# A change to a kernel

A Trainium2 kernel in Tile. Each change is traced through the code before it is run; then its result is given, and at the end why.

## The inputs

From the reference program:

~~~python
D_MODEL = 1024
BATCH = 1
SEQ = 256
DEPTH = 1
N_HEADS_A = 8
N_KV_HEADS_A = 2
HEAD_DIM_A = 64
IDX_HEADS = 8
IDX_DIM = 64
TOPK_MAX = 256
Q_BLOCK = 128
CONV_CH = 512
CONV_WIDTH = 31
N_MEM = 256
MEM_HEADS = 4
MEM_HEAD_DIM = 128
N_BRANCHES = 3
N_GROUPS = 4
EXPERTS_PER_GROUP = 8
N_EXPERTS = N_GROUPS * EXPERTS_PER_GROUP
TOP_K_INNER = 2
D_FF_EXPERT = 256
ROPE_THETA = 10000.0
EPS = 1e-6
SPLIT_SIZES = (
    N_HEADS_A * HEAD_DIM_A,
    N_KV_HEADS_A * HEAD_DIM_A,
    N_KV_HEADS_A * HEAD_DIM_A,
    IDX_HEADS * IDX_DIM,
    IDX_DIM,
    IDX_HEADS,
    2 * CONV_CH,
    MEM_HEADS * MEM_HEAD_DIM,
    N_BRANCHES * D_MODEL,
)
IN_COLS = sum(SPLIT_SIZES)
DEPTH_2 = 2
HEAD_DIM = 64
MIX_WIDTH = D_MODEL
ATT_Q_HEADS = (MIX_WIDTH // 2) // HEAD_DIM
ATT_KV_HEADS = 2
ATT_GROUP = ATT_Q_HEADS // ATT_KV_HEADS
ATT_WIDTH = ATT_Q_HEADS * HEAD_DIM
ATT_KV_WIDTH = ATT_KV_HEADS * HEAD_DIM
WINDOW = 128
BLOCK = 128
RWKV_HEADS = (MIX_WIDTH // 4) // HEAD_DIM
N_MOD = 9
def setup_inputs(seed=0):
    out = dict(first_inputs(seed))
    for name, value in second_inputs(seed + 1).items():
        if name != "x":
            out[name + "_2"] = value
    return out
def setup_inputs(seed=0):
    import zlib
    import numpy as np
    out = dict(_drawn_inputs(seed))
    spreads = {}
    factors = {'b_gate': 8.0,
     'ln_b': 4.933,
     'g_mem': 3.443,
     'g_qm': 8.0,
     'g_km': 3.572,
     'b_re': 8.0,
     'att_q_gain_2': 7.604,
     'att_k_gain_2': 7.569,
     'att_sinks_2': 12.271,
     'rwkv_w_w2_2': 8.0,
     'rwkv_a0_2': 3.63,
     'rwkv_a_w2_2': 4.054,
     'rwkv_k_k_2': 2.67,
     'rwkv_gn_w_2': 3.482,
     'rwkv_gn_b_2': 21.868}
    for name, (base, spread) in spreads.items():
        noise = np.random.default_rng([zlib.crc32(name.encode()), seed]).standard_normal(out[name].shape)
        drawn = base * np.exp(spread * noise) if base else spread * noise
        out[name] = __import__('jax').numpy.asarray(drawn.astype(out[name].dtype))
    for name, factor in factors.items():
        out[name] = (out[name] * factor).astype(out[name].dtype)
    return out
~~~

## The kernel

This version passes the check below. Parts that the changes do not touch are left out, as marked.

~~~python
import math
from contextlib import ExitStack, contextmanager
import numpy as np
import concourse.bacc as bacc
import concourse.bass as bass
import concourse.tile as tile
from concourse import mybir
from concourse.bass_utils import run_bass_kernel_spmd
F32 = mybir.dt.float32
F32R = mybir.dt.float32r
I32 = mybir.dt.int32
AF = mybir.ActivationFunctionType
ALU = mybir.AluOpType
AX = mybir.AxisListType
PSUM = bass.MemoryType.PSUM
P = 128
D = 1024
KT = D // P
S = 256
NT = S // P
DFF = 2816
FT = DFF // P
EPS = 1e-6
GN_EPS = 64e-5
NEG = -1e30
GONE = -3e38
CAP = 32
CHUNK = 2048
BEHIND = 2000
TAPS = 1000
AHEAD = 300
B1P = 4
MXP = 1
NX = 4
LEAD = 2
AM = 1
ADA = 5
LATE = 0
AP = (0, 2)
MEM_SCALE = 128 ** -0.5
def _offsets(spec):
    off, at = {}, 0
    for name, n in spec:
        off[name] = (at, n)
        at += n
    return off, at
PV_SPEC = [("ones", 1), ("g_mix", 8), ("ident", 128), ("g_mem", 8), ("g_ffn", 8), ("b_gate", 24), ("conv_w", 124), ("conv_b", 4),
           ("ln_g", 4), ("ln_b", 4), ("c", 8)]
for _l in range(2):
    PV_SPEC += [(f"b_ada{_l}", 72), (f"g_ffn1{_l}", 8), (f"g_mix{_l}", 8), (f"g_ffn2{_l}", 8),
                (f"conv_w{_l}", 6), (f"mu{_l}", 8), (f"a0{_l}", 2), (f"k_k{_l}", 2), (f"k_a{_l}", 2),
                (f"r_k{_l}", 2), (f"gn_w{_l}", 2), (f"gn_b{_l}", 2)]
PV_OFF, PV_N = _offsets(PV_SPEC)
PV0 = 9
BV_SPEC = [("g_qa", 64), ("g_k3", 192), ("g_qm", 128), ("g_km", 128), ("b_r", 36)]
for _l in range(2):
    BV_SPEC += [(f"sinks{_l}", 8), (f"q_gain{_l}", 64), (f"k_gain{_l}", 64)]
BV_OFF, BV_N = _offsets(BV_SPEC)
CS_SPEC = [("rope", 256), ("bias", 512), ("tri", 256), ("blk", 128),
           ("iota", 32)]
CS_OFF, CS_N = _offsets(CS_SPEC)
def _constants():
    c = np.zeros((P, CS_N), np.float32)
    def put(name, a):
        o, n = CS_OFF[name]
        c[:, o : o + n] = np.asarray(a, np.float32).reshape(P, n)
# ... lines 67 to 81 left out
def _level_masks():
    p = np.arange(P)
    lv = []
    for l in range(7):
        s, t = p[:, None] >> l, p[None, :] >> l
        lv.append(((s >> 1) == (t >> 1)) & (s % 2 == 0) & (t % 2 == 1))
    return np.concatenate(lv, axis=1).astype(np.float32)
class Stream:
    def __init__(self, K, name, parts=1):
        self.parts = parts
        self.K, self.ap, self.at, self.live = K, K.aps[name], 0, None
    def raw(self):
        n = self.ap.shape[-1]
        t = self.K.wraw.tile([P, CHUNK], F32, tag="w", name=f"w{self.K.uid()}")
        for c in range(0, n, n // self.parts):
            self.K.nc.sync.dma_start(t[:, c : c + n // self.parts], self.ap[self.at][:, c : c + n // self.parts])
        self.parts = 1
        self.at += 1
        return t
    def split(self):
        n = self.ap.shape[-1]
        w = self.raw()
        out = []
        half = n // 2
        self.K.fill(1)
        for i in range(2):
            out.append(self.K.split(w[:, i * half : (i + 1) * half], half))
        return out
    def tiles(self):
        while True:
            for hi, lo in self.split():
                for j in range(hi.shape[-1] // P):
                    yield hi[:, j * P : (j + 1) * P], lo[:, j * P : (j + 1) * P]
class Kern:
    def __init__(self, ctx, tc, aps):
        self.ctx, self.tc, self.nc, self.aps = ctx, tc, tc.nc, aps
        self.n = 0
        self.filler = None
        self.px, self.bank = "", "pb"
        self.pool_split, self.nsplit = 0, 0
        self.bufs = {"sq": 2, "nt": 2, "adap": 1, "pa": 3, "pb": 1}
        nc = self.nc
        pool = lambda name, bufs, **k: ctx.enter_context(tc.tile_pool(name=name, bufs=bufs, **k))
        self.const = pool("const", 1)
        self.wraw = pool("wraw", 5)
        self.wsp = pool("wsp", 3)
        self.xp = pool("xp", 1)
        self.hp = pool("hp", 2)
        self.small = pool("small", 3)
        self.pmm = pool("pmm", 3, space=PSUM)
        self.paux = pool("paux", 4, space=PSUM)
        cs = self.const.tile([P, CS_N], F32, name="cs")
        pv = self.const.tile([P, PV_N], F32, name="pv")
        bv = self.const.tile([P, BV_N], F32, name="bv")
        nc.scalar.dma_start(pv[:, :PV0], aps["pv"][:, :PV0])
        self.cs_t, self.pv_t, self.bv_t = cs, pv, bv
        self.ident = self.PV("ident")
        self.ones = self.PV("ones")
        self.mod = [self.const.tile([P, 72], F32, name=f"mod{l}") for l in range(2)]
        self.ada_s = [Stream(self, f"w_ada{l}") for l in range(2)]
        self.mhalf = self.const.tile([P, 8], F32, name="mhalf")
        nc.gpsimd.memset(self.mhalf, -0.5)
    def uid(self):
        self.n += 1
        return self.n
    def C(self, name):
        o, n = CS_OFF[name]
        return self.cs_t[:, o : o + n]
    def PV(self, name):
        o, n = PV_OFF[name]
        return self.pv_t[:, o : o + n]
    def BV(self, name):
        o, n = BV_OFF[name]
        return self.bv_t[:, o : o + n]
    @contextmanager
    def on(self, name, bank):
        old = self.px, self.bank
        self.px, self.bank = name, bank
        yield
        self.px, self.bank = old
    def T(self, pool, shape, tag, dt=F32):
        if tag in ("g1", "g2", "b4", "ca", "cyt", "cy") or pool is self.small:
            tag = self.px + tag
        kw = {"bufs": self.bufs[tag]} if tag in self.bufs else {}
        return pool.tile(shape, dt, tag=tag, name=f"{tag}{self.uid()}", **kw)
    def S(self, n, tag="sm"):
        return self.T(self.small, [P, n], f"{tag}{n}")
    def mm(self):
        return self.T(self.pmm, [P, 512], "mm")
    def aux(self):
        return self.T(self.paux, [P, 512], self.bank)
    def split(self, w, n):
        hi = self.T(self.wsp, [P, CHUNK // 2], "wh", F32R)
        lo = self.T(self.wsp, [P, CHUNK // 2], "wl", F32R)
        self.nc.scalar.activation(hi[:, :n], w, AF.Copy)
        self.nsplit += 1
        eng = self.nc.gpsimd if self.pool_split and self.nsplit % self.pool_split == 0 else self.nc.vector
        eng.tensor_tensor(lo[:, :n], w, hi[:, :n].bitcast(F32), op=ALU.subtract)
        return hi[:, :n], lo[:, :n]
    def mm3(self, out, a, b, start, stop):
        nc = self.nc
        nc.tensor.matmul(out, a[0], b[0], start=start, stop=False)
        nc.tensor.matmul(out, a[0], b[1], start=False, stop=False)
        nc.tensor.matmul(out, a[1], b[0], start=False, stop=stop)
    def X(self):
        hi, lo = self.T(self.xp, [P, KT, S], "xh", F32R), self.T(self.xp, [P, KT, S], "xl", F32R)
        return [hi[:, k, :] for k in range(KT)], [lo[:, k, :] for k in range(KT)], (hi, lo)
    def fm(self, tiles, n, kts, X, consume, lead=False):
        for i in range(0, n, 2):
            if lead and i == 0:
# ... lines 192 to 202 left out
            consume(i, ps)
    def fm_raw(self, tiles, n, kts, X, consume):
        for i in range(0, n, 2):
            ps = [self.T(self.paux, [P, 512], "pa") if i % 4 == 0 else self.mm() for _ in range(2)]
            ps = [p[:, : S + 2] for p in ps]
            ws = [next(tiles) for _ in range(2 * kts)] if i < LEAD else None
            order = [(j, kt) for kt in range(kts) for j in range(2)] if ws else [(j, kt) for j in range(2) for kt in range(kts)]
            for j, kt in order:
                w = ws[j * kts + kt] if ws else next(tiles)
                self.mm3(ps[j], w, (X[0][kt], X[1][kt]), kt == 0, kt == kts - 1)
            consume(i, ps)
    def tm(self, stream, n, X, nchunk=2):
        ps = [self.mm()[:, :n] for _ in range(NT)]
        kt = 0
        for c in range(nchunk):
            for hi, lo in stream.split():
                for j in range(KT // nchunk // 2):
                    for tt in range(NT):
                        s = slice(tt * P, tt * P + P)
                        self.mm3(ps[tt], (X[0][kt][:, s], X[1][kt][:, s]),
                                 (hi[:, j * n : (j + 1) * n], lo[:, j * n : (j + 1) * n]), kt == 0, kt == KT - 1)
                    kt += 1
        return ps
    def rstd(self, ssq, n, scale, eps):
        t = self.S(n)
        r = self.S(n)
        self.nc.vector.tensor_scalar(t, ssq, scale, eps, op0=ALU.mult, op1=ALU.add)
        self.nc.gpsimd.tensor_tensor(r, t, self.mhalf[:, :n], op=ALU.pow)
        return r
    def tok_bc(self, r):
        ps = self.aux()[:, :S]
        for tt in range(NT):
            self.nc.tensor.matmul(ps[:, tt * P : tt * P + P], r[:, tt : tt + 1].to_broadcast([P, P]), self.ident,
                                  start=True, stop=True)
        return ps
    def tok_rstd(self, src, kts, scale, eps):
        ssq = [self.aux()[:, :1], self.mm()[:, :1]]
        with self.tc.high_priority(AHEAD):
            for kt in range(kts):
                sq = self.T(self.xp, [P, S], "sq")
                self.nc.scalar.activation(sq, src[:, kt, :], AF.Square)
                for tt in range(NT):
                    self.nc.tensor.matmul(ssq[tt], sq[:, tt * P : tt * P + P], self.ones,
                                          start=kt == 0, stop=kt == kts - 1)
        t = self.S(NT)
        r = self.S(NT)
        for tt in range(NT):
            self.nc.vector.tensor_scalar(t[:, tt : tt + 1], ssq[tt], scale, eps, op0=ALU.mult, op1=ALU.add)
        self.nc.gpsimd.tensor_tensor(r, t, self.mhalf[:, :NT], op=ALU.pow)
        return r
    def rms_stats(self, src, kts, scale, eps):
        return self.tok_bc(self.tok_rstd(src, kts, scale, eps))
    def scaled(self, sc, out, src, g, sh):
        nc = self.nc
        hi, lo = out
        with self.tc.high_priority(AHEAD):
            if sh is not None:
                s2 = sh.unsqueeze(2).to_broadcast([P, KT, 2])
                nc.scalar.copy(hi[:, :, S:], s2)
                nc.vector.tensor_sub(lo[:, :, S:], s2, hi[:, :, S:].bitcast(F32))
            for kt in range(KT):
                nc.scalar.activation(hi[:, kt, :S], src[:, kt, :], AF.Copy, scale=g[:, kt : kt + 1])
                nc.vector.scalar_tensor_tensor(lo[:, kt, :S], src[:, kt, :], g[:, kt : kt + 1], hi[:, kt, :S].bitcast(F32),
                                               op0=ALU.mult, op1=ALU.subtract)
        rb = self.T(sc, [P, S], "rb")
        nc.scalar.copy(rb, self.rms_stats(src, KT, 1.0 / D, EPS))
        return rb
    def norm(self, src, g, sh, X):
        nc = self.nc
        self.apply(src, g, sh, self.rms_stats(src, KT, 1.0 / D, EPS), X)
    def apply(self, src, g, sh, r, X):
        nc = self.nc
        for kt in range(KT):
            t = self.T(self.xp, [P, S], "nt")
            nc.vector.scalar_tensor_tensor(t, src[:, kt, :], g[:, kt : kt + 1], r, op0=ALU.mult, op1=ALU.mult)
            hi, lo = X[0][kt], X[1][kt]
            if sh is None:
                nc.scalar.activation(hi, t, AF.Copy)
                nc.vector.tensor_sub(lo, t, hi.bitcast(F32))
            else:
                s = sh[:, kt : kt + 1]
                nc.scalar.activation(hi, t, AF.Identity, bias=s, scale=1.0)
                nc.vector.scalar_tensor_tensor(lo, t, s, hi.bitcast(F32), op0=ALU.add, op1=ALU.subtract)
    def hilo(self, ps, hi, lo):
        self.nc.scalar.activation(hi, ps, AF.Copy)
        self.nc.vector.tensor_sub(lo, ps, hi.bitcast(F32))
    def rope_tables(self, pool, gain, heads, tag):
        nc = self.nc
        cg = self.T(pool, [P, NT, heads, 64], tag + "c")
        sg = self.T(pool, [P, NT, heads, 64], tag + "s")
        rope = self.C("rope").rearrange("p (t a b) -> p t a b", t=NT, a=4)
        g = gain.rearrange("p (h a b) -> p h a b", h=heads, a=2)
        for tt in range(NT):
            cv = cg[:, tt].rearrange("p h (a b) -> p h a b", a=2)
# ... lines 297 to 302 left out
        return cg, sg
    def rope(self, pool, src, cos, sin, heads, out):
        nc = self.nc
        t = self.T(pool, [P, heads, 64], "g2" if heads > 4 else "g1")
        nc.vector.tensor_tensor(out, src, cos, op=ALU.mult)
        nc.vector.tensor_tensor(t[:, :, 0:32], src[:, :, 32:64], sin[:, :, 0:32], op=ALU.mult)
        nc.vector.tensor_tensor(t[:, :, 32:64], src[:, :, 0:32], sin[:, :, 32:64], op=ALU.mult)
        nc.vector.tensor_add(out, out, t)
    def head_rms(self, pool, ps, heads, hd, out):
        nc = self.nc
        n = heads * hd
        sq = self.T(pool, [P, n], "g2")
        nc.scalar.activation(sq, ps, AF.Square)
        ssq = self.S(heads)
        nc.vector.reduce_sum(ssq, sq.rearrange("p (h d) -> p h d", h=heads), axis=AX.X)
        r = self.rstd(ssq, heads, 1.0 / hd, EPS)
        nc.vector.tensor_tensor(out, ps.rearrange("p (h d) -> p h d", h=heads),
                                r.unsqueeze(2).to_broadcast([P, heads, hd]), op=ALU.mult)
    def tposes(self, srcs):
        ps = self.aux()
        for i, s in enumerate(srcs):
            self.nc.tensor.transpose(ps[:, i * P : i * P + P], s, self.ident)
        return ps
    def pipe(self, units):
        live = []
        for u in units:
            next(u)
            live.append(u)
            if len(live) > 1:
                next(live.pop(0), None)
        for u in live:
            next(u, None)
    def softmax(self, s, sm, nkt, pT, t):
        nc = self.nc
        rc = self.S(2, "rc")
        nc.vector.reciprocal(rc, sm)
        nc.gpsimd.tensor_tensor(s, s, rc.unsqueeze(2).to_broadcast([P, 2, nkt * P]), op=ALU.mult)
        yield
        tp = self.tposes([s[:, a, kt * P : kt * P + P] for kt in range(nkt) for a in range(2)])
        tp = tp.rearrange("p (k a b) -> p k a b", k=2, a=2)
        for kt in range(nkt):
            nc.scalar.copy(pT[kt][:, :, t, :], tp[:, kt])
    def attention(self, pool, qT, kb, vtok, bias, sink, out_hi, out_lo):
        nc = self.nc
        def unit(tt, t, pT):
# ... lines 348 to 362 left out
            for a in range(2):
                nc.scalar.activation(s[:, a, :], s[:, a, :], AF.Exp, bias=nmx[:, a : a + 1], scale=1.0,
                                     accum_out=sm[:, a : a + 1])
            if sink is not None:
# ... lines 367 to 371 left out
            if t < 3:
                return
            po = self.aux()
            for kv in range(2):
                for kt in range(nkt):
                    nc.tensor.matmul(po[kv * 64 : kv * 64 + 64, :], vtok[:, kt, kv * 64 : kv * 64 + 64],
                                     pT[kt][:, kv].rearrange("p t q -> p (t q)"), start=kt == 0, stop=kt == nkt - 1)
            sl = slice(tt * P, tt * P + P)
            self.hilo(po.rearrange("p (t q) -> p t q", t=4), out_hi[:, :, sl], out_lo[:, :, sl])
        def units():
            for tt in range(NT):
                pT = [self.T(pool, [P, 2, 4, P], "b4") for _ in range(tt + 1)]
                for t in range(4):
                    yield unit(tt, t, pT)
        self.pipe(units())
    def block1(self):
        nc, aps = self.nc, self.aps
        with ExitStack() as es:
            self.bufs.update(dg1=3, dg2=3, db4=3, mg2=2, mb4=4, cg1=2, o8=4)
            sc = es.enter_context(self.tc.tile_pool(name="b1", bufs=1))
            o8 = lambda dt=F32: self.T(sc, [P, 2, 4, S], "o8", dt)
            xT = self.T(self.hp, [P, KT, S], "h")
            for q in range(2):
                nc.sync.dma_start(xT[:, 4 * q : 4 * q + 4, :], aps["xT"][:, 4 * q : 4 * q + 4, :])
            with self.tc.high_priority(-LATE):
                nc.scalar.dma_start(self.pv_t[:, PV0:], aps["pv"][:, PV0:])
                nc.scalar.dma_start(self.cs_t, aps["cs"])
                nc.scalar.dma_start(self.bv_t, aps["bv"])
            raw = [o8(F32R).rearrange("p a k s -> p (a k) s") for _ in range(2)]
            rb = self.scaled(sc, raw, xT, self.PV("g_mix"), None)
            raw = [[t[:, k, :] for k in range(KT)] for t in raw]
            X = self.X()
            self.apply(xT, self.PV("g_mix"), None, rb, X)
            self.ada_start()
            self.pool_split = B1P
            with self.on("c", "pb"):
                u = self.conv_glu(sc, raw, rb)
                mT = self.T(self.wraw, [P, KT, S], "w")
                nc.sync.dma_start(mT, aps["mT"])
                with self.tc.high_priority(-TAPS):
                    y = self.conv_taps(sc, u, self.T(self.hp, [P, KT, S], "h")[:, :4, :])
            with self.on("m", "pb"):
                hi, lo = (o8(F32R).rearrange("p a k s -> p (a k) s") for _ in range(2))
                M = [hi[:, k, :] for k in range(KT)], [lo[:, k, :] for k in range(KT)]
                with self.on("", "pb"):
                    self.norm(mT, self.PV("g_mem"), None, M)
            with self.on("d", "pa"):
                qiT, qaT, kba, kbi, va, wi = self.dsa_in(sc, X)
                oa = o8(F32R)
                bias = self.dsa_index(sc, qiT, kbi, wi)
                self.attention(sc, qaT, kba, va, bias, None, oa[:, 0], oa[:, 1])
            with self.on("m", "pb"):
                kmT, vm = self.memory_kv(sc, M)
                qmT = self.memory_q(sc, X)
            with self.on("c", "adap"):
                ob = o8(F32R)
                self.conv_norm(sc, y, ob)
            with self.on("m", "pb"):
                om = o8(F32R)
                self.memory_attention(sc, kmT, vm, qmT, om)
            self.pool_split = 0
            bg = self.half_vec(self.PV("b_gate"), 24)
            gm = o8().rearrange("p a k s -> p (a k) s")
            acc = self.T(self.hp, [P, KT, S], "h")
            gs, bs = Stream(self, "w_gt").tiles(), Stream(self, "w_br").tiles()
            def gate(b, dst):
                def f(i, ps):
                    for j in range(2):
                        col = b * KT + i + j
                        nc.scalar.activation(dst(i + j), ps[j], AF.Tanh, bias=bg[:, col : col + 1], scale=0.5)
                return f
            def mult(g, ps):
                nc.vector.scalar_tensor_tensor(g, g, 1.0, ps, op0=ALU.add, op1=ALU.mult)
            def branch_b(i, ps):
                for j in range(2):
                    mult(gm[:, i + j, :], ps[j])
            def branch_m(i, ps):
                for j in range(2):
                    mult(acc[:, i + j, :], ps[j])
                    nc.gpsimd.tensor_tensor(acc[:, i + j, :], acc[:, i + j, :], gm[:, i + j, :], op=ALU.add)
# ... lines 452 to 457 left out
                def branch_a(i, ps):
                    for j in range(2):
                        mult(th[j], ps[j])
                        nc.vector.tensor_add(acc[:, p + j, :], acc[:, p + j, :], th[j])
                self.fm(gs, 2, KT, X, lambda i, ps: gate(0, lambda n: th[n % 2])(p, ps))
                self.fm(bs, 2, 4, self.rows(oa), branch_a)
            M = self.X()
            for n in range(KT):
                self.hilo(acc[:, n, :], M[0][n], M[1][n])
            def resid(i, ps):
                for j in range(2):
                    h = xT[:, i + j, :]
                    nc.vector.scalar_tensor_tensor(h, ps[j], 0.5, h, op0=ALU.mult, op1=ALU.add)
            self.fm(Stream(self, "w_o").tiles(), KT, KT, M, resid)
            return xT
    def dsa_in(self, sc, X):
        nc = self.nc
        ka, sa = self.rope_tables(sc, self.BV("g_k3"), 3, "k3")
        qa_c, qa_s = self.rope_tables(sc, self.BV("g_qa"), 1, "qa")
        rope = self.C("rope").rearrange("p (t a b) -> p t a b", t=NT, a=2)
        kba = self.T(sc, [P, 2, S], "kba")
        kbi = self.T(sc, [P, 2, S], "kbi")
        nc.gpsimd.memset(kba, 0.0)
        nc.gpsimd.memset(kbi, 0.0)
        va = self.T(sc, [P, NT, P], "va")
        wi = self.T(sc, [P, NT, 8], "wi")
        ps = self.tm(Stream(self, "w_ka"), 328, X)
        for tt in range(NT):
            sl = slice(tt * P, tt * P + P)
            nc.scalar.copy(va[:, tt, :], ps[tt][:, 192:320])
            nc.vector.tensor_scalar_mul(wi[:, tt, :], ps[tt][:, 320:328], 64 ** -0.5 * 8 ** -0.5)
            kn = self.T(sc, [P, 3, 64], "g1")
            self.head_rms(sc, ps[tt][:, :192], 3, 64, kn)
            kr = self.T(sc, [P, 4, 64], "g1")
            self.rope(sc, kn, ka[:, tt], sa[:, tt], 3, kr[:, 0:3, :])
            nc.vector.tensor_copy(kr[:, 3, :], kr[:, 2, :])
            krf = kr.rearrange("p h d -> p (h d)")
            tp = self.tposes([krf[:, :P], krf[:, P:]])
            for i, kb in enumerate((kba, kbi)):
                nc.scalar.copy(kb[0:64, 0, sl], tp[0:64, i * P : i * P + P])
                nc.scalar.copy(kb[64:128, 1, sl], tp[64:128, i * P : i * P + P])
        def heads_q(stream, norm):
            ps = self.tm(stream, 512, X)
            qT = self.T(sc, [P, 4, S], "b4")
            for tt in range(NT):
                qr = self.T(sc, [P, 8, 64], "g2")
                if norm:
                    qn = self.T(sc, [P, 8, 64], "g2")
                    self.head_rms(sc, ps[tt], 8, 64, qn)
                    c = qa_c[:, tt].to_broadcast([P, 8, 64])
                    s = qa_s[:, tt].to_broadcast([P, 8, 64])
                else:
                    qn = ps[tt].rearrange("p (h d) -> p h d", h=8)
                    c = rope[:, tt, 0:1].to_broadcast([P, 8, 64])
                    s = rope[:, tt, 1:2].to_broadcast([P, 8, 64])
                self.rope(sc, qn, c, s, 8, qr)
                qf = qr.rearrange("p h d -> p (h d)")
                tp = self.tposes([qf[:, t * P : t * P + P] for t in range(4)])
                nc.scalar.copy(qT[:, :, tt * P : tt * P + P], tp.rearrange("p (t q) -> p t q", t=4))
            return qT
        qiT = heads_q(Stream(self, "w_qi"), False)
        qaT = heads_q(Stream(self, "w_qa"), True)
        return qiT, qaT, kba, kbi, va, wi
# ... lines 521 to 547 left out
    def half_vec(self, v, n):
        t = self.T(self.small, [P, n], f"hv{n}")
        self.nc.vector.tensor_scalar_mul(t, v, 0.5)
        return t
    def rows(self, o):
        return [o[:, 0, k, :] for k in range(4)], [o[:, 1, k, :] for k in range(4)]
    def mem_heads(self, sc, ps, tt, out, gain):
        nc = self.nc
        n = self.T(sc, [P, 4, P], "g2")
        self.head_rms(sc, ps, 4, P, n)
        if gain is not None:
            nc.gpsimd.tensor_tensor(n, n, gain.unsqueeze(1).to_broadcast([P, 4, P]), op=ALU.mult)
        tp = self.tposes([n[:, h, :] for h in range(4)])
        nc.scalar.copy(out[:, :, tt * P : tt * P + P], tp.rearrange("p (h q) -> p h q", h=4))
# ... lines 562 to 567 left out
        ps = self.tm(Stream(self, "w_km"), 512, M)
        for tt in range(NT):
            self.mem_heads(sc, ps[tt], tt, kT, gg)
        ps = self.tm(Stream(self, "w_vm"), 512, M)
# ... lines 572 to 574 left out
    def memory_q(self, sc, X):
        ps = self.tm(Stream(self, "w_qm"), 512, X)
        qT = self.T(sc, [P, 4, S], "b4")
        for tt in range(NT):
            self.mem_heads(sc, ps[tt], tt, qT, None)
        return qT
    def memory_attention(self, sc, kT, vt, qT, o):
# ... lines 582 to 605 left out
        def units():
            for h2 in range(2):
                p = self.T(sc, [P, NT, 2, NT, P], "b4")
                for tt in range(NT):
                    yield unit(h2, tt, [p[:, kt] for kt in range(NT)])
        self.pipe(units())
    def conv_glu(self, sc, X, rb):
        nc = self.nc
        pad = 30
        u = self.T(sc, [P, 4, pad + S], "cu")
        nc.gpsimd.memset(u[:, :, :pad], 0.0)
        def glu(i, ps):
            t = self.T(self.xp, [P, S], "nt")
            a = u[:, i // 2, pad:]
            nc.vector.tensor_mul(t, ps[1], rb)
            nc.vector.tensor_mul(a, ps[0], rb)
            nc.scalar.activation(t, t, AF.Tanh, scale=0.5)
            nc.vector.scalar_tensor_tensor(a, t, 1.0, a, op0=ALU.add, op1=ALU.mult)
        self.fm(Stream(self, "w_cv", 2).tiles(), 8, KT, X, glu, lead=True)
        return u
    def conv_taps(self, sc, u, y):
        nc = self.nc
        cw = self.PV("conv_w").rearrange("p (c j) -> p c j", c=4)
        for c in range(4):
            acc = y[:, c, :]
            if c in AP:
                nc.scalar.activation(acc, u[:, c, 0:S], AF.Copy, scale=cw[:, c, 0:1])
                for j in range(1, 31):
                    t = self.T(sc, [P, S], "g1")
                    if j % AM:
                        nc.scalar.activation(t, u[:, c, j : j + S], AF.Copy, scale=cw[:, c, j : j + 1])
                    else:
                        nc.gpsimd.tensor_tensor(t, u[:, c, j : j + S], cw[:, c, j : j + 1].to_broadcast([P, S]), op=ALU.mult)
                    nc.gpsimd.tensor_tensor(acc, acc, t, op=ALU.add)
            else:
                nc.vector.tensor_scalar(acc, u[:, c, 0:S], cw[:, c, 0:1], None, op0=ALU.mult)
                for j in range(1, 31):
                    nc.vector.scalar_tensor_tensor(acc, u[:, c, j : j + S], cw[:, c, j : j + 1], acc,
                                                   op0=ALU.mult, op1=ALU.add)
        return y
    def conv_norm(self, sc, y, o):
        nc = self.nc
        for c in range(4):
            nc.vector.tensor_scalar(y[:, c, :], y[:, c, :], 0.5, self.PV("conv_b")[:, c : c + 1], op0=ALU.mult, op1=ALU.add)
        mean = self.aux()[:, :S]
        for c in range(4):
            nc.tensor.matmul(mean, self.ones.to_broadcast([P, P]), y[:, c, :], start=c == 0, stop=c == 3)
        mb = self.T(sc, [P, S], "g1")
        nc.scalar.activation(mb, mean, AF.Copy, scale=1.0 / 512)
        nc.vector.tensor_sub(y, y, mb.unsqueeze(1).to_broadcast([P, 4, S]))
        r = self.rms_stats(y, 4, 1.0 / 512, EPS)
        hg = self.half_vec(self.PV("ln_g"), 4)
        hb = self.half_vec(self.PV("ln_b"), 4)
        for c in range(4):
            z = self.T(sc, [P, S], "g1")
            t = self.T(sc, [P, S], "g1")
            nc.vector.scalar_tensor_tensor(z, y[:, c, :], hg[:, c : c + 1], r, op0=ALU.mult, op1=ALU.mult)
            nc.scalar.activation(t, z, AF.Tanh, bias=hb[:, c : c + 1], scale=1.0)
            nc.scalar.activation(z, z, AF.Identity, bias=hb[:, c : c + 1], scale=1.0)
            nc.vector.scalar_tensor_tensor(z, t, 1.0, z, op0=ALU.add, op1=ALU.mult)
            self.hilo(z, o[:, 0, c, :], o[:, 1, c, :])
    def moe(self, h):
        with ExitStack() as es:
            self.bufs.update(g1=4, wx=NX)
            sc = es.enter_context(self.tc.tile_pool(name="moe", bufs=1))
            es.enter_context(self.on("", "pa"))
            self.experts(sc, h)
    def experts(self, sc, h):
            nc, aps = self.nc, self.aps
            seq = [0]
            def weights(stream):
                seq[0] += 1
                if seq[0] % (NX + 5) > NX or seq[0] % (NX + 5) == 0:
                    return stream.raw()
                t = self.T(sc, [P, CHUNK], "wx")
                nc.sync.dma_start(t, stream.ap[stream.at])
                stream.at += 1
                return t
# ... lines 684 to 689 left out
            def load():
                return ahead.pop(0) if ahead else weights(next(loads))
# ... lines 692 to 709 left out
            L = self.T(sc, [P, NT, 36], "L")
# ... lines 711 to 719 left out
            def W(name, *shape):
                return self.T(sc, [P, NT, *shape], name)
            def bc(v, n):
                return v.unsqueeze(2).to_broadcast([P, NT, n])
            def first(v, n, tag):
                mx, eq, mn, oh = W(tag + "m", 1)[:, :, 0], W(tag + "e", n), W(tag + "n", 1)[:, :, 0], W(tag + "o", n)
                nc.vector.reduce_max(mx, v, axis=AX.X)
                nc.vector.tensor_tensor(eq, v, bc(mx, n), op=ALU.is_equal)
                nc.vector.scalar_tensor_tensor(eq, eq, -100.0, i32[:, :n].unsqueeze(1).to_broadcast([P, NT, n]),
                                               op0=ALU.mult, op1=ALU.add)
                nc.vector.tensor_reduce(mn, eq, axis=AX.X, op=ALU.min)
                nc.vector.tensor_tensor(oh, eq, bc(mn, n), op=ALU.is_equal)
                return mx, oh
# ... lines 733 to 789 left out
            G = self.T(sc, [P, NT, 32 * CAP], "G", F32R)
            CW = self.T(sc, [P, NT, 32 * CAP], "CW")
            CT = self.T(sc, [P, 8, S], "CT")
# ... lines 793 to 815 left out
            for g in range(8):
# ... lines 817 to 832 left out
                if g == 0:
                    gather(1)
                sg = self.T(sc, [P, S], "g1")
                hid = self.T(sc, [P, S], "g1")
                nc.scalar.activation(sg, ps[:, :S], AF.Silu)
                nc.vector.tensor_mul(hid, sg, ps[:, S:])
                tp = self.tposes([hid[:, :P], hid[:, P:]])
                hT = self.T(sc, [P, 2, P], "g1")
                nc.scalar.copy(hT, tp[:, :S].rearrange("p (k q) -> p k q", k=2))
                py = [self.mm(), self.mm()]
                for kt in range(2):
# ... lines 844 to 848 left out
                y = self.T(sc, [P, D], "y")
                for nb in range(2):
                    nc.scalar.copy(y[:, nb * 512 : nb * 512 + 512], py[nb])
                for q in range(4):
                    ps = self.aux().rearrange("p (a b) -> p a b", a=2)
                    for a in range(2):
                        dm = 2 * q + a
                        nc.tensor.matmul(ps[:, a, :], y[:, dm * P : dm * P + P], CT[:, g, :], start=True, stop=True)
                    hv = h[:, 2 * q : 2 * q + 2, :]
                    nc.vector.tensor_add(hv, hv, ps)
    def moe_dense(self, sc, h, x, acc, scr, M1, M2, w1, w2):
        nc, aps = self.nc, self.aps
        r = self.rms_stats(h, KT, 1.0 / D, EPS)
        g = self.PV("g_ffn")
        for kt in range(KT):
            nc.vector.scalar_tensor_tensor(x[:, kt, :], h[:, kt, :], g[:, kt : kt + 1], r, op0=ALU.mult, op1=ALU.mult)
        wc = self.T(sc, [P, NT, 32], "wc")
        for tt in range(NT):
            nc.vector.tensor_scalar(wc[:, tt, :], M1[:, tt, :], w1[:, tt : tt + 1], None, op0=ALU.mult)
            nc.vector.scalar_tensor_tensor(wc[:, tt, :], M2[:, tt, :], w2[:, tt : tt + 1], wc[:, tt, :],
                                           op0=ALU.mult, op1=ALU.add)
        nc.vector.memset(acc, 0.0)
        for e in range(32):
            g, j = divmod(e, 4)
            c = slice(j * 512, j * 512 + 512)
            for kt in range(KT):
                nc.sync.dma_start(scr[kt][:, :512], aps["w_up"][g * 8 + kt, :, c])
            for q in range(4):
                nc.sync.dma_start(scr[q][:, 512:], aps["w_dn"][g * 4 + q, :, c])
            hid = self.T(sc, [P, 2, S], "dh")
            for i in range(2):
                ps = [self.mm()[:, :S], self.mm()[:, :S]]
                for b in range(2):
                    n = 2 * b + i
                    for kt in range(KT):
                        nc.tensor.matmul(ps[b], scr[kt][:, n * P : n * P + P], x[:, kt, :], start=kt == 0, stop=kt == KT - 1)
                nc.scalar.activation(hid[:, i, :], ps[0], AF.Silu)
                nc.vector.tensor_mul(hid[:, i, :], hid[:, i, :], ps[1])
            for tt in range(NT):
                for nb in range(2):
                    ps = self.mm()
                    for kt in range(2):
                        nc.tensor.matmul(ps, hid[:, kt, tt * P : tt * P + P], scr[2 * kt + nb][:, 512:], start=kt == 0, stop=kt == 1)
                    a = acc[:, tt, nb * 512 : nb * 512 + 512]
                    nc.vector.scalar_tensor_tensor(a, ps, wc[:, tt, e : e + 1], a, op0=ALU.mult, op1=ALU.add)
        for tt in range(NT):
            for q in range(2):
                tp = self.tposes([acc[:, tt, (4 * q + j) * P : (4 * q + j + 1) * P] for j in range(4)])
                hv = h[:, 4 * q : 4 * q + 4, tt * P : tt * P + P]
                nc.vector.tensor_add(hv, hv, tp.rearrange("p (j q) -> p j q", j=4))
    def ada_start(self):
        nc = self.nc
        c = self.PV("c")
        t = self.S(8, "ca")
        nc.scalar.activation(t, c, AF.Tanh, scale=0.5)
        nc.vector.scalar_tensor_tensor(t, t, 1.0, c, op0=ALU.add, op1=ALU.mult)
        nc.vector.tensor_scalar_mul(t, t, 0.5)
        self.cact = self.const.tile([P, KT, 32], F32, name="cact")
        nc.vector.tensor_copy(self.cact, t.unsqueeze(2).to_broadcast([P, KT, 32]))
        self.filler = self.ada_steps(0, range(ADA))
    def fill(self, n):
        for _ in range(n):
            if self.filler is not None and next(self.filler, None) is None:
                self.filler = None
    def ada_steps(self, l, units, pool=None):
        halves = self.ada_halves(l, pool)
        for unit in units:
            yield from self.ada(l, unit, halves)
# ... lines 917 to 930 left out
    def ada(self, l, unit, halves):
# ... lines 932 to 934 left out
        ps = self.T(self.paux, [P, 512], "adap")[:, :n]
        for kt in range(KT):
            for j in range(4):
                if j % per == 0:
                    w = next(halves)
                nc.tensor.matmul(ps[32 * j : 32 * j + 32, :], self.cact[:, kt, :], w[:, j % per * n : (j % per + 1) * n],
                                 start=kt == 0, stop=kt == KT - 1)
            if (per == 2 or kt % 2 == 1) and kt < KT - 1:
                yield True
        sb = w[:, :n]
        nc.scalar.copy(sb, ps)
        nq = n // P
        with self.on("ada", "adap"):
            tp = self.tposes([sb[:, q * P : q * P + P] for q in range(nq)])
        dst = slice(unit * 16, unit * 16 + 4 * nq)
        src = tp[:, : nq * P].rearrange("p (q j r) -> p j q r", q=nq, j=4)[:, :, :, 0]
        nc.vector.tensor_tensor(self.mod[l][:, dst].rearrange("p (j q) -> p j q", j=4), src,
                                self.PV(f"b_ada{l}")[:, dst].rearrange("p (j q) -> p j q", j=4), op=ALU.add)
        yield True
    def M(self, l, i):
        return self.mod[l][:, 8 * i : 8 * i + 8]
    def gain(self, l, g, i):
        t = self.S(8, "gsc")
        self.nc.vector.scalar_tensor_tensor(t, self.M(l, i), 1.0, self.PV(g), op0=ALU.add, op1=ALU.mult)
        return t
    def ffn(self, l, h, f):
        nc = self.nc
        base = 0 if f == 1 else 6
        with ExitStack() as es:
            self.bufs.update(g1=6)
            sc = es.enter_context(self.tc.tile_pool(name=f"ffn{l}{f}", bufs=1))
            where = (self.xp, ("xh", "xl")) if (l, f) == (1, 1) else (sc, ("gxh", "gxl"))
            pool, tags = where
            raw = [self.T(pool, [P, KT, S + 2], t, F32R) for t in tags]
            rb = self.scaled(sc, raw, h, self.gain(l, f"g_ffn{f}{l}", base + 1), self.M(l, base))
            X = [[t[:, k, :] for k in range(KT)] for t in raw]
            gt = self.S(8, "gt")
            nc.vector.tensor_scalar(gt, self.M(l, base + 2), 0.5, 0.5, op0=ALU.mult, op1=ALU.add)
            hh = self.T(sc, [P, FT, S], "hh", F32R)
            hl = self.T(sc, [P, FT, S], "hl", F32R)
            def act(i, ps):
                n = i // 2
                s, u = self.T(sc, [P, S], "g1"), self.T(sc, [P, S], "g1")
                b = self.S(2, "fb")
                for j, t in enumerate((s, u)):
                    nc.vector.tensor_copy(b[:, j : j + 1], ps[j][:, S : S + 1])
                    nc.vector.tensor_mul(t, ps[j][:, :S], rb)
                nc.scalar.activation(s, s, AF.Silu, bias=b[:, 0:1], scale=1.0)
                nc.vector.scalar_tensor_tensor(u, u, b[:, 1:2], s, op0=ALU.add, op1=ALU.mult)
                self.hilo(u, hh[:, n, :], hl[:, n, :])
            self.fm_raw(Stream(self, f"w_f{f}i{l}").tiles(), 2 * FT, KT, X, act)
            def resid(i, ps):
                for j in range(2):
                    v = h[:, i + j, :]
                    nc.vector.scalar_tensor_tensor(v, ps[j], gt[:, i + j : i + j + 1], v, op0=ALU.mult, op1=ALU.add)
            H = [hh[:, k, :] for k in range(FT)], [hl[:, k, :] for k in range(FT)]
            self.fm(Stream(self, f"w_f{f}o{l}").tiles(), KT, FT, H, resid)
    def mixer(self, l, h):
        nc, aps = self.nc, self.aps
        with ExitStack() as es:
            self.bufs.update(g1=4, g2=3, rg1=4, rg2=13, rb4=4, ag2=2, ab4=3, cg1=3, rp=2)
            sc = es.enter_context(self.tc.tile_pool(name=f"mix{l}", bufs=1))
            X = self.X()
            self.norm(h, self.gain(l, f"g_mix{l}", 4), self.M(l, 3), X)
            gt = self.S(8, "gt")
            nc.vector.tensor_scalar_add(gt, self.M(l, 5), 1.0)
            mixw = self.T(self.wraw, [P, CHUNK], "w")[:, :1920]
            nc.sync.dma_start(mixw, aps[f"mixw{l}"])
            with self.on("r", "pa"):
                sh = [self.T(sc, [P, 2, S], "g2") for _ in range(4)]
            mu = self.PV(f"mu{l}")
            def shift(i, ps):
                p = self.T(sc, [P, 2, S + 1], "rp")
                nc.gpsimd.memset(p[:, :, 0:1], 0.0)
                for j in range(2):
                    n = i + j
                    nc.scalar.copy(p[:, j, 1:], ps[j])
                    d = self.T(sc, [P, S], "g1")
                    nc.vector.tensor_sub(d, p[:, j, 0:S], p[:, j, 1:])
                    nc.vector.scalar_tensor_tensor(sh[i // 2][:, j, :], d, mu[:, n : n + 1], p[:, j, 1:],
                                                   op0=ALU.mult, op1=ALU.add)
            self.fm(Stream(self, f"w_mr{l}").tiles(), 8, KT, X, shift, lead=True)
            self.pool_split = MXP
            Y = self.X()
            mark = self.tc.cur_priority
            rope_g = self.T(sc, [P, P], "gqk")
            for a in range(2):
                nc.gpsimd.tensor_tensor(rope_g[:, a * 64 : a * 64 + 64], self.BV(f"q_gain{l}"), self.BV(f"k_gain{l}"), op=ALU.mult)
            with self.on("a", "pb"):
                qT = self.T(sc, [P, 4, S], "b4")
            kb = self.T(sc, [P, 2, S], "kb")
            nc.gpsimd.memset(kb, 0.0)
            vt = self.T(sc, [P, NT, P], "vt")
            ps = self.tm(Stream(self, f"w_mk{l}"), 256, X)
# ... lines 1029 to 1051 left out
            def conv_in(i, ps):
                if i < 4:
                    c = self.T(sc, [P, S], "g1")
                    nc.scalar.copy(c, ps[0])
                    nc.vector.tensor_mul(u[:, i // 2, 2:], c, ps[1])
                else:
                    for j in range(2):
                        b = self.T(sc, [P, S], f"cb{j}")
                        nc.scalar.copy(b, ps[j])
                        cg.append(b)
# ... lines 1062 to 1073 left out
            def resid(i, ps):
                for j in range(2):
                    v = h[:, i + j, :]
                    nc.vector.scalar_tensor_tensor(v, ps[j], gt[:, i + j : i + j + 1], v, op0=ALU.mult, op1=ALU.add)
# ... lines 1078 to 1081 left out
    def rwkv(self, l, sc, sh, mixw, Y):
        nc = self.nc
        V = lambda name: self.PV(f"{name}{l}")
# ... lines 1085 to 1090 left out
        nc.scalar.activation(gd, gd, AF.Tanh, scale=0.5)
# ... lines 1092 to 1097 left out
        nc.scalar.activation(ld, ld, AF.Tanh, scale=0.5)
# ... lines 1099 to 1113 left out
        at = t2()
# ... lines 1115 to 1143 left out
        nc.gpsimd.tensor_tensor(kr, kr, self.mhalf, op=ALU.pow)
# ... lines 1145 to 1171 left out
        AB, AK = [], []
# ... lines 1173 to 1183 left out
        YT = self.rwkv_inverse(sc, AB, lvl)
# ... lines 1185 to 1279 left out
def _tiles(w, order):
    return [w[:, n * P : (n + 1) * P].reshape(-1, P, P) for n in order]
def _pairs(w, order=None):
    t = _tiles(w, range(w.shape[1] // P) if order is None else order)
    return [x for n in t for x in n]
def _chunks(tiles):
    a = np.stack(tiles).reshape(-1, CHUNK // P, P, P)
    return np.ascontiguousarray(a.transpose(0, 2, 1, 3)).reshape(-1, P, CHUNK)
def _tokmajor(w, nchunk=2):
    k, n = w.shape
    a = w.reshape(nchunk, k // P // nchunk, P, n).transpose(0, 2, 1, 3)
    return np.ascontiguousarray(a).reshape(nchunk, P, -1)
def _heads(w):
    return w.reshape(w.shape[0], 2, 4, 64).transpose(0, 2, 1, 3).reshape(w.shape[0], 512)
def _headrows(w):
    return w.reshape(2, 4, 64, w.shape[1]).transpose(1, 0, 2, 3).reshape(512, w.shape[1])
def _feat(v):
    return np.asarray(v).reshape(-1, P).T
# ... lines 1298 to 1302 left out
    def put(a, off, name, v):
        o, n = off[name]
        a[: v.shape[0], o : o + n] = v
    put(pv, PV_OFF, "ident", np.eye(P))
    put(pv, PV_OFF, "ones", np.ones((P, 1)))
    def pvec(name, v):
        put(pv, PV_OFF, name, _feat(v))
    def bvec(name, v):
        put(bv, BV_OFF, name, np.broadcast_to(np.asarray(v).reshape(1, -1), (P, np.asarray(v).size)))
# ... lines 1312 to 1364 left out
        at, rw, cv = np.split(m, [768, 1792], axis=1)
# ... lines 1366 to 1379 left out
def _program(ctx, tc, aps, out):
    K = Kern(ctx, tc, aps)
# ... lines 1382 to 1384 left out
    K.filler = None
    K.moe(h)
    aw = ctx.enter_context(tc.tile_pool(name="aw", bufs=2))
# ... lines 1388 to 1397 left out
def kernel(**inputs):
# ... lines 1399 to 1401 left out
    for name, a in arrays.items():
        aps[name] = nc.dram_tensor(f"in_{name}", a.shape, F32, kind="ExternalInput").ap()
    out = nc.dram_tensor("out", (P, KT, S), F32, kind="ExternalOutput").ap()
# ... lines 1405 to 1411 left out
~~~

## The check

Each version is built for the chip and then run in the instruction-level simulator with its race detector on. The run must end, and the outputs must be finite and agree with the reference within bounds. A version can fail by a data race, a semaphore race, a deadlock, NaN or inf, wrong values, a read of memory that it has not written, or a refusal by the build. The simulator fills memory that was never written with NaN and refuses most reads of bytes that still belong to an earlier tile. Tile gives a tile its slot at its first write; tiles of one tag take their slots in the order in which the code first writes them, while other ready work may be reordered; a deadlock over slots is found when the kernel is built.

## Change 1, to the kernel above

~~~diff
--- before.py
+++ after.py
@@ -34,8 +34,9 @@
 NX = 4
 LEAD = 2
 AM = 1
-ADA = 5
-LATE = 0
+ADA = 3
+FILL0 = 2
+FILL1 = 0
 AP = (0, 2)
 MEM_SCALE = 128 ** -0.5
 def _offsets(spec):
@@ -103,7 +104,9 @@
         w = self.raw()
         out = []
         half = n // 2
-        self.K.fill(1)
+        self.K.nsp += 1
+        if self.K.nsp > FILL0 and (self.K.nsp > FILL1 or self.K.nsp % 2):
+            self.K.fill(1)
         for i in range(2):
             out.append(self.K.split(w[:, i * half : (i + 1) * half], half))
         return out
@@ -118,7 +121,7 @@
         self.n = 0
         self.filler = None
         self.px, self.bank = "", "pb"
-        self.pool_split, self.nsplit = 0, 0
+        self.pool_split, self.nsplit, self.nsp = 0, 0, 0
         self.bufs = {"sq": 2, "nt": 2, "adap": 1, "pa": 3, "pb": 1}
         nc = self.nc
         pool = lambda name, bufs, **k: ctx.enter_context(tc.tile_pool(name=name, bufs=bufs, **k))
@@ -250,8 +253,17 @@
             self.nc.vector.tensor_scalar(t[:, tt : tt + 1], ssq[tt], scale, eps, op0=ALU.mult, op1=ALU.add)
         self.nc.gpsimd.tensor_tensor(r, t, self.mhalf[:, :NT], op=ALU.pow)
         return r
-    def rms_stats(self, src, kts, scale, eps):
-        return self.tok_bc(self.tok_rstd(src, kts, scale, eps))
+    def rms_stats(self, r, src, kts, scale, eps):
+        nc = self.nc
+        ps = self.aux()[:, :S]
+        with self.tc.high_priority(AHEAD):
+            for kt in range(kts):
+                sq = self.T(self.xp, [P, S], "sq")
+                nc.scalar.activation(sq, src[:, kt, :], AF.Square)
+                nc.tensor.matmul(ps, self.ones.to_broadcast([P, P]), sq, start=kt == 0, stop=kt == kts - 1)
+        nc.vector.tensor_scalar(r, ps, scale, eps, op0=ALU.mult, op1=ALU.add)
+        nc.gpsimd.tensor_tensor(r, r, self.mhalf[:, 0:1].to_broadcast([P, S]), op=ALU.pow)
+        return r
     def scaled(self, sc, out, src, g, sh):
         nc = self.nc
         hi, lo = out
@@ -264,12 +276,10 @@
                 nc.scalar.activation(hi[:, kt, :S], src[:, kt, :], AF.Copy, scale=g[:, kt : kt + 1])
                 nc.vector.scalar_tensor_tensor(lo[:, kt, :S], src[:, kt, :], g[:, kt : kt + 1], hi[:, kt, :S].bitcast(F32),
                                                op0=ALU.mult, op1=ALU.subtract)
-        rb = self.T(sc, [P, S], "rb")
-        nc.scalar.copy(rb, self.rms_stats(src, KT, 1.0 / D, EPS))
-        return rb
-    def norm(self, src, g, sh, X):
-        nc = self.nc
-        self.apply(src, g, sh, self.rms_stats(src, KT, 1.0 / D, EPS), X)
+        return self.rms_stats(self.T(sc, [P, S], "rb"), src, KT, 1.0 / D, EPS)
+    def norm(self, sc, tag, src, g, sh, X):
+        nc = self.nc
+        self.apply(src, g, sh, self.rms_stats(self.T(sc, [P, S], tag), src, KT, 1.0 / D, EPS), X)
     def apply(self, src, g, sh, r, X):
         nc = self.nc
         for kt in range(KT):
@@ -387,13 +397,13 @@
     def block1(self):
         nc, aps = self.nc, self.aps
         with ExitStack() as es:
-            self.bufs.update(dg1=3, dg2=3, db4=3, mg2=2, mb4=4, cg1=2, o8=4)
+            self.bufs.update(rb=1, dg1=3, dg2=3, db4=3, mg2=2, mb4=4, cg1=2, o8=4)
             sc = es.enter_context(self.tc.tile_pool(name="b1", bufs=1))
             o8 = lambda dt=F32: self.T(sc, [P, 2, 4, S], "o8", dt)
             xT = self.T(self.hp, [P, KT, S], "h")
             for q in range(2):
                 nc.sync.dma_start(xT[:, 4 * q : 4 * q + 4, :], aps["xT"][:, 4 * q : 4 * q + 4, :])
-            with self.tc.high_priority(-LATE):
+            with self.tc.high_priority(-20):
                 nc.scalar.dma_start(self.pv_t[:, PV0:], aps["pv"][:, PV0:])
                 nc.scalar.dma_start(self.cs_t, aps["cs"])
                 nc.scalar.dma_start(self.bv_t, aps["bv"])
@@ -414,7 +424,7 @@
                 hi, lo = (o8(F32R).rearrange("p a k s -> p (a k) s") for _ in range(2))
                 M = [hi[:, k, :] for k in range(KT)], [lo[:, k, :] for k in range(KT)]
                 with self.on("", "pb"):
-                    self.norm(mT, self.PV("g_mem"), None, M)
+                    self.norm(sc, "rb", mT, self.PV("g_mem"), None, M)
             with self.on("d", "pa"):
                 qiT, qaT, kba, kbi, va, wi = self.dsa_in(sc, X)
                 oa = o8(F32R)
@@ -653,7 +663,7 @@
         mb = self.T(sc, [P, S], "g1")
         nc.scalar.activation(mb, mean, AF.Copy, scale=1.0 / 512)
         nc.vector.tensor_sub(y, y, mb.unsqueeze(1).to_broadcast([P, 4, S]))
-        r = self.rms_stats(y, 4, 1.0 / 512, EPS)
+        r = self.rms_stats(self.T(sc, [P, S], "rb"), y, 4, 1.0 / 512, EPS)
         hg = self.half_vec(self.PV("ln_g"), 4)
         hb = self.half_vec(self.PV("ln_b"), 4)
         for c in range(4):
@@ -858,7 +868,7 @@
                     nc.vector.tensor_add(hv, hv, ps)
     def moe_dense(self, sc, h, x, acc, scr, M1, M2, w1, w2):
         nc, aps = self.nc, self.aps
-        r = self.rms_stats(h, KT, 1.0 / D, EPS)
+        r = self.rms_stats(scr[0][:, :S], h, KT, 1.0 / D, EPS)
         g = self.PV("g_ffn")
         for kt in range(KT):
             nc.vector.scalar_tensor_tensor(x[:, kt, :], h[:, kt, :], g[:, kt : kt + 1], r, op0=ALU.mult, op1=ALU.mult)
@@ -961,7 +971,7 @@
         nc = self.nc
         base = 0 if f == 1 else 6
         with ExitStack() as es:
-            self.bufs.update(g1=6)
+            self.bufs.update(rb=1, g1=6)
             sc = es.enter_context(self.tc.tile_pool(name=f"ffn{l}{f}", bufs=1))
             where = (self.xp, ("xh", "xl")) if (l, f) == (1, 1) else (sc, ("gxh", "gxl"))
             pool, tags = where
@@ -995,7 +1005,7 @@
             self.bufs.update(g1=4, g2=3, rg1=4, rg2=13, rb4=4, ag2=2, ab4=3, cg1=3, rp=2)
             sc = es.enter_context(self.tc.tile_pool(name=f"mix{l}", bufs=1))
             X = self.X()
-            self.norm(h, self.gain(l, f"g_mix{l}", 4), self.M(l, 3), X)
+            self.norm(sc, "g1", h, self.gain(l, f"g_mix{l}", 4), self.M(l, 3), X)
             gt = self.S(8, "gt")
             nc.vector.tensor_scalar_add(gt, self.M(l, 5), 1.0)
             mixw = self.T(self.wraw, [P, CHUNK], "w")[:, :1920]
~~~

### Trace

**Step 1. The diff, hunk by hunk.**
- Constants: `ADA` goes 5 to 3, `LATE` goes, and `FILL0 = 2` and `FILL1 = 0` arrive.
- `Stream.split`: a counter `nsp` gates `fill(1)`. This shifts where filler steps fall, and so the use of tag `adap` and of `w` slots.
- `Kern.__init__`: `nsp` starts at 0.
- `rms_stats`: takes a destination `r` [P,256]. It uses one `aux` bank, tag `sq`, a ones-broadcast matmul and a GpSimd `pow`.
- `scaled` and `norm`: the result goes in an SBUF tile, tag `rb` or a given tag.
- `block1`: `rb=1`, load priority -20, and `norm(sc, "rb", ...)`.
- `conv_norm`: `rb` tile. `moe_dense`: `scr[0][:, :S]`. `ffn`: `rb=1`. `mixer`: tag `g1`.

**Step 2. Is the new `rms_stats` legal and equal in value?** `self.ones.to_broadcast([P, P])` as stationary operand already appears in `conv_norm` for `mean`. With all-ones `lhsT`, every output partition holds the sum over partitions of `sq`, so `ps[p, s]` is the token's sum of squares, broadcast as `tok_bc` gave it. Output is 256 fp32 = 1 KiB, in one bank. `start=kt == 0` clears the bank's bits and the other matmuls accumulate; no second group lives in that tile. VectorE reads one PSUM operand and writes SBUF. GpSimd then sees only `r` and `mhalf`, both SBUF; the Trainium skill's PSUM page bars that engine from PSUM, and nothing here breaks that. `mhalf` is written by `nc.gpsimd.memset(self.mhalf, -0.5)`. A broadcast in1 on GpSimd already occurs in `conv_taps`. The in-place `pow` maps each element to itself.

**Step 3. Who writes `ones` before the first read?** `PV_SPEC` begins `("ones", 1), ("g_mix", 8)`, columns 0 to 8, and `PV0 = 9` is loaded first in `__init__`. The first `scaled` needs only these; `ident` is no longer needed there. The delayed bulk load stays traced before `ada_start` reads `c`, and a negative priority is already used in `high_priority(-TAPS)`. Data dependencies remain tracked.

**Step 4. Tag `rb` with one slot in `b1`.** Three tiles: from `scaled`, from `norm`, from `conv_norm`. The first is last read by `glu` in `conv_glu` and by `self.apply(xT, ...)`, both traced before `norm`. The second is last read by `apply` for M. The third is read by `conv_norm`'s own loop. `"rb"` is not in the prefix list of `T`, so all share the slot, in sequence, with no cycle. In `mixer`, `g1` has 4 slots; `r` is the first and is released after `apply`, before `shift` takes any. No space grows there beyond existing slots.

**Step 5. `moe_dense`: does `scr[0]` clash?** `r` is read by the `x` loop, and `scr[0]` is next written by `nc.sync.dma_start(scr[kt][:, :512], ...)`, traced afterwards, so the WAR is tracked. `x` must be disjoint from `scr`, since both are read by one matmul in the loop. `h`, needed for the final add, must be separate as well. Where `scr` comes from is left out; `M1` and `w1` are read after `r` is written, but the printed `W` shape makes such values small tiles of their own tags.

**Step 6. Filler arithmetic.** A unit covers 16 of 72 columns. Full units have `nq = 4`, n = 512, and halves of 1024 give per = 2: seven mid yields and a last one, 8 steps. Three units take 24 steps. Printed splits up to `conv_norm`: `w_cv` 64 tiles / 16 = 4, then `w_ka`, `w_qi`, `w_qa`, `w_km`, `w_vm`, `w_qm` at 2 each: 16. Old fills there: 16, exactly two finished units. New fills: splits 1 and 2 are skipped (`nsp > 2` is false), `FILL1 = 0` is always passed, so 14. Unit 1 is at kt 0..5 and its `ps` is live.

**Step 7. Is that a deadlock?** `"adap"` has 1 slot, and `conv_norm` runs under `on("c", "adap")`, so `mean = self.aux()` must wait until unit 1's `ps` is released. Its last accessor is `nc.scalar.copy(sb, ps)`, traced at fill 16, in the second `w_gt` split, later in code than `mean`. The question is whether that fill depends on `conv_norm`. Fills 15 and 16 sit in splits 17 and 18, each called after `self.raw()` and before the hi/lo split. They need `w` slots in the order w_gt0, ada15, w_gt1, ada16.

**Step 8. Following that chain.** Tag `w` has 5 slots. When ada16 wants one, the five before it are w_qm1, ada14, w_gt0, ada15 and w_gt1. w_qm1 is freed by its split, which needs `wh`/`wl` slots freed by `tm` matmuls into `mm`, then `mem_heads` on `pb`; none touches `y`, `ob` or `adap`. ada14 is freed by its matmuls. So fills 15 and 16 can run.

The opposite direction: `om` and `gm` are in `o8` behind `ob`, so gate outputs may stall in `mm` until `ob` is first written. `acc` is a third `hp` tile and waits on `y`. Neither is needed by the ada matmuls, which read `cact` and `w`. Once copied, `ps` frees the slot, `mean` goes, then the statistics bank, then unit 1's `tp`, which is in code order. ada16's `w` tile is held until `tp`, but `conv_norm` needs no `w` tile. The wait resolves by reordering ready work, with no cycle.

**Step 9. The statistics bank itself.** `mean` is released by `nc.scalar.activation(mb, mean, ...)`, before the second `adap` tile is written. The `Square` activations read `y` after `tensor_sub` and the matmuls read their `sq`, so priority cannot lift them past it. Elsewhere the bank is `pb` or `pa`, and one tile is now used where `tok_rstd` plus `tok_bc` took two of the bank and an `mm`; pressure falls.

**Step 10. Units 3 and 4.** `block1` has 4 + 12 + 12 + 6 + 4 = 38 splits, so 36 fills, above 24. Units 0 to 2 give columns 0 to 47, that is `M(0, 0..5)`, what `ffn` 1 and `mixer` read. `M(0, 6..8)` belongs to units 3 and 4, whose issue in `_program` and whose half stream in `ada_halves` are left out. Unit 2 ends on a whole raw (kt 7 takes both halves), so stream position `at` is consistent by the printed code. No printed line shows a missing write.

**Step 11. Weighing.** `tok_rstd` stays defined for other callers, and the only printed use of `LATE` is replaced. The riskiest new access is `mean` on the single `adap` slot while unit 1 is open; it closes through `nc.scalar.copy(sb, ps)` at fill 16, which depends on nothing in `conv_norm`. The remaining doubt is the unseen driver for units 3 and 4. The forecast is a pass.

Verdict before the run: it passes the check (chance of passing: 77 in 100).

### Result

The version passed the check.

## Why change 1 passed

A near version deadlocked:

~~~text
DeadlockException: Deadlock detected!
Tile rhv22807_16947 (needed by I-16948, InstTensorScalarPtr from kernel.py::560) is waiting for a slot of tag 'rhv2' of pool 'small' (bufs=3); all of that tag's slots are held by rhv21818_10612, rhv21819_10614, rhv22806_16945.
Tile pb426_1875 (needed by I-1876, InstMatmult from kernel.py::598) is waiting for a slot of tag 'pb' of pool 'paux' (bufs=1); all of that tag's slots are held by pb425_1868.
Tile mm460_2122 (needed by I-2139, InstMatmult from kernel.py::186) is waiting for a slot of tag 'mm' of pool 'pmm' (bufs=3); all of that tag's slots are held by mm437_1913, mm444_1980, mm452_2054.
[cut]
~~~

From that version to this one:

~~~diff
--- before.py
+++ after.py
@@ -398,5 +398,5 @@
         nc, aps = self.nc, self.aps
         with ExitStack() as es:
-            self.bufs.update(dg1=3, dg2=3, db4=3, mg2=2, mb4=4, cg1=2, o8=4)
+            self.bufs.update(rb=1, dg1=3, dg2=3, db4=3, mg2=2, mb4=4, cg1=2, o8=4)
             sc = es.enter_context(self.tc.tile_pool(name="b1", bufs=1))
             o8 = lambda dt=F32: self.T(sc, [P, 2, 4, S], "o8", dt)
@@ -664,5 +664,5 @@
         nc.scalar.activation(mb, mean, AF.Copy, scale=1.0 / 512)
         nc.vector.tensor_sub(y, y, mb.unsqueeze(1).to_broadcast([P, 4, S]))
-        r = self.rms_stats(self.T(sc, [P, S], "g1"), y, 4, 1.0 / 512, EPS)
+        r = self.rms_stats(self.T(sc, [P, S], "rb"), y, 4, 1.0 / 512, EPS)
         hg = self.half_vec(self.PV("ln_g"), 4)
         hb = self.half_vec(self.PV("ln_b"), 4)
@@ -972,5 +972,5 @@
         base = 0 if f == 1 else 6
         with ExitStack() as es:
-            self.bufs.update(g1=6)
+            self.bufs.update(rb=1, g1=6)
             sc = es.enter_context(self.tc.tile_pool(name=f"ffn{l}{f}", bufs=1))
             where = (self.xp, ("xh", "xl")) if (l, f) == (1, 1) else (sc, ("gxh", "gxl"))
~~~

The place that could most easily break is `conv_norm`, where the statistic moved from a PSUM bank to an SBUF tile that lives through the whole channel loop. The call sits under `self.on("c", "adap")`, so `T` turns `"g1"` into `cg1`, and `block1` sets `cg1=2`. Each trip writes `z`, then `t`, and reads both in the closing `scalar_tensor_tensor` and so needs two slots. `r` is read again for `z` in every trip.

The passing line takes `self.T(sc, [P, S], "rb")`. `"rb"` is not in the list that gets a prefix, so `z` and `t` have both `cg1` slots. `mb` gives its slot back after `tensor_sub`, and the earlier `rb` tiles have their last reads traced before this one.

The near version took `"g1"` there. Its two missing `rb=1` entries change nothing, since both pools are opened with `bufs=1`. `r` holds one slot until the last `z`, the first `z` holds the other until `hilo` has read it, which comes after `t` is read, and `t` never gets one. That count comes from the code; the rule that a tile takes a slot at its first write comes from the stated check. The printed part of the message names `rhv2`, `pb` and `mm`, not `cg1`, and the rest is cut; those waits are likely downstream of this stall. Tile found it while building, so no program reached a chip.

The trace in hindsight. The forecast was right. What closes the main risk is the remark in step 4 that `"rb"` is not in the prefix list of `T`, but no step counts `cg1` in `conv_norm`, with two slots against `z`, `t` and a possible `r`. Step 11 names `mean` on `adap` as the riskiest access instead; the near version's fault lies elsewhere. The splits recount as 4 + 12 = 16, the fills as 14, and `block1` as 38 splits with 36 fills.

Steps 6 to 8 rest partly on left-out lines: `per`, `ada_halves` and the order of the `w_gt` and `w_br` splits. The pass settles, for the simulator, that the open unit does not deadlock and that the unseen driver of units 3 and 4 does no harm the check sees.

To carry over. When a value moves from PSUM into an SBUF tile that outlives a loop, resolve its tag through the name prefix and count that tag's slots against every tile the loop holds at once.
